# A change to a kernel

A Trainium2 kernel in raw Bass. Each change is traced through the code before it is run; then its result is given, and at the end why.

## The inputs

From the reference program:

~~~python
D_MODEL = 1024
BATCH = 1
SEQ = 256
DEPTH = 2
CTX_LEN = 256
GRID_W = 64
MLA_HEADS = 4
QK_NOPE = 64
QK_ROPE = 32
V_DIM = 64
Q_LORA = 256
KV_LORA = 128
ATTN_W = MLA_HEADS * V_DIM
Q_BLOCK = 128
ROPE_BASE = 10000.0
AXIS_DIM = QK_ROPE // 2
AXIS_FREQS = AXIS_DIM // 2
CONV_W = 256
CONV_K = 31
FOURIER_W = 256
FOURIER_GROUPS = 4
FOURIER_GDIM = FOURIER_W // FOURIER_GROUPS
SGU_W = 256
SGU_GROUPS = 4
SGU_GDIM = SGU_W // SGU_GROUPS
CHUNK = 128
MIX_W = ATTN_W + CONV_W + FOURIER_W + SGU_W
Q_OFF = 0
KV_OFF = Q_OFF + Q_LORA
ROPE_OFF = KV_OFF + KV_LORA
CONV_OFF = ROPE_OFF + QK_ROPE
FOUR_OFF = CONV_OFF + 2 * CONV_W
SGU_OFF = FOUR_OFF + FOURIER_W
GATE_OFF = SGU_OFF + 2 * SGU_W
IN_DIM = GATE_OFF + MIX_W
RMS_EPS = 1e-6
LN_EPS = 1e-5
N_MIX_HEADS = 16
HEAD_DIM = D_MODEL // N_MIX_HEADS
N_HEADS_DIL = 6
DILATED_PAIRS = ((128, 1), (512, 4), (2048, 16))
N_HEADS_DIFF = 4
DIFF_QK_DIM = HEAD_DIM // 2
N_HEADS_SB = 6
D_IN = sum(IN_SIZES)
D_FF = 2816
NORM_EPS = 1e-6
def setup_inputs(seed=0):
    out = dict(first_inputs(seed))
    for name, value in second_inputs(seed + 1).items():
        if name != "x":
            out[name + "_2"] = value
    return out
def setup_inputs(seed=0):
    import zlib
    import numpy as np
    out = dict(_drawn_inputs(seed))
    spreads = {}
    factors = {'ctx': 4.5,
     'b_ada': 3.865,
     'norm_g': 5.325,
     'q_norm_g': 8.0,
     'kv_norm_g': 8.0,
     'conv_b': 8.0,
     'conv_ln_g': 8.0,
     'conv_ln_b': 35.131,
     'b_pw': 25.939,
     'b_fourier': 23.341,
     'sgu_ln_g': 8.0,
     'sgu_ln_b': 8.0,
     'diff_subln_gain_2': 14.577}
    for name, (base, spread) in spreads.items():
        noise = np.random.default_rng([zlib.crc32(name.encode()), seed]).standard_normal(out[name].shape)
        drawn = base * np.exp(spread * noise) if base else spread * noise
        out[name] = __import__('jax').numpy.asarray(drawn.astype(out[name].dtype))
    for name, factor in factors.items():
        out[name] = (out[name] * factor).astype(out[name].dtype)
    return out
~~~

## The kernel

This version passes the check below. Parts that the changes do not touch are left out, as marked.

~~~python
from contextlib import ExitStack
import numpy as np
import concourse.bass as bass
from concourse import mybir
F32 = mybir.dt.float32
F32R = mybir.dt.float32r
ACT = mybir.ActivationFunctionType
ALU = mybir.AluOpType
AXX = mybir.AxisListType.X
P = 128
D = 1024
KD = D // P
T = 256
TT = 512
RMS_EPS = 1e-6
# ... lines 16 to 24 left out
FG_DIM = 64
# ... lines 26 to 31 left out
N_DIL, N_DIFF, N_SB = 6, 4, 6
FF = 2816
FFN_PAIRS = FF // (2 * P)
FFN_CHUNKS = FF // P
FFN_SLOTS = 3 * FFN_PAIRS
# ... lines 37 to 44 stand in the diff
        self.nc, self.ctx, self.table = nc, ctx, table
        self.sems, self.counts = {}, {}
    def sem(self, stage):
        if stage not in self.sems:
            self.sems[stage] = self.ctx.enter_context(self.nc.semaphore(stage))
        return self.sems[stage]
    def done(self, stage, *key):
        s = self.sem(stage)
        self.counts[stage] = self.counts.get(stage, 0) + 1
        self.table[(stage,) + key] = self.counts[stage]
        return s, 1
    def at(self, stage, *key):
        return self.sem(stage), self.table.get((stage,) + key, 1)
def constants():
# ... lines 59 to 66 left out
    scale = 1.0 / np.sqrt(T * FG_DIM)
# ... lines 68 to 127 left out
PROJ2, PB2 = [], {}
for s, (_, kind, blocks) in enumerate(MIX_SLOTS):
# ... lines 130 to 133 left out
for _, kind, blocks, _ in PROJ2:
# ... lines 135 to 139 left out
def program(nc, I, out, table):
    ctx = ExitStack()
    with ctx:
        def sb(name, shape, scope=ctx, dt=F32):
            return scope.enter_context(nc.sbuf_tensor(name, shape, dt))
        M = Marks(nc, ctx, table)
        done, at = M.done, M.at
# ... lines 147 to 151 left out
        X = sb("residual", [P, 2, D])
# ... lines 153 to 157 left out
        stat = sb("stat", [P, 64])
        eps = sb("eps", [P, 4])
        gain_row = sb("gain_row", [P, D])
        ytmp = sb("scaled_out", [P, 2, 512])
        norm_row, norm_diag = ytmp[:, 0, 0:T], ytmp[:, 1, 0:T]
        lam_in = sb("lambda_in", [P, 2, 128])
        lamv = sb("lambda", [P, 2, 8])
        first = ctx.enter_context(ExitStack())
# ... lines 166 to 203 left out
        U = carve(1024).rearrange("p (j n) -> p j n", j=2)
# ... lines 205 to 213 left out
        XN2 = sb("x_scaled_2", [P, 2, D])
# ... lines 215 to 218 left out
        hbuf = sb("hidden", [P, 2, T])
        sgate = sb("silu_gate", [P, 2, T])
        gsum = sb("gate_sum", [P, 2, T])
# ... lines 222 to 231 left out
        unread = sgate[:, :, :].rearrange("p a b -> p (a b)")
# ... lines 233 to 242 left out
        B = [ctx.enter_context(nc.psum_tensor(f"bank{i}", [P, 512], F32)) for i in range(8)]
        slot_loaded = [M.sem(f"slot{i}_loaded") for i in range(RING)]
        s_silu, s_h, s_hh, s_hl = (M.sem(n) for n in ("silu_ready", "hidden_ready", "hidden_high_ready", "hidden_low_ready"))
        s_added, s_gate, s_up = M.sem("gate_parts_added"), M.sem("gate_sum_ready"), M.sem("up_sum_ready")
        s_high, s_low, s_used = (M.sem(n) for n in ("unit_high_ready", "unit_low_ready", "unit_used"))
# ... lines 248 to 258 left out
        def add(name, items):
# ... lines 260 to 282 left out
        SITES = [("ffn", 0), ("mix", 0), ("ffn", 1), ("ffn", 2), ("mix", 1), ("ffn", 3)]
        for kind, n in SITES:
# ... lines 285 to 291 left out
        UNITS2, unit_base = [], []
        for kind, n in SITES:
# ... lines 294 to 323 left out
        def step(v, j, per):
            return v if j is None else j * per + v
        def y_out(i, t, hf):
            return (s_used, unit_base[i + 1]) if (t, hf) == (1, 1) else at("y_ready", "site", i, t, hf)
        def unit_source(U):
            n, half, kind = UNITS2[U]
# ... lines 330 to 357 left out
        def _(sp):
# ... lines 359 to 376 left out
            def ffn(idx):
# ... lines 378 to 406 left out
        def _(pool):
# ... lines 408 to 486 left out
        def _(act):
# ... lines 488 to 527 left out
            def layer(L):
# ... lines 529 to 609 left out
                for j in range(2):
                    act.wait_ge(*at("conv_centred", L, j))
                    A(sq[:, j, 0:nq], cacc[:, j, 0:nq], ACT.Square).then_inc(*done("conv_square", L, j))
# ... lines 613 to 615 left out
                A(stat[:, 40:40 + nq // P], stat[:, 33:33 + 2 * (nq // P):2], ACT.Sqrt, bias=eps[:, 1:2]).then_inc(*done("v_root", L))
                act.wait_ge(*at("conv_var", L))
                act.wait_ge(*at("q_latent", L, 1))
                A(rq[:, 0, 0:nq], B[5][:, 0:nq], ACT.Sqrt, bias=eps[:, 1:2], scale=1.0 / 256).then_inc(*done("conv_root", L))
                gate_silu(3)
                gate_silu(4)
                for q in range(2):
                    act.wait_ge(*at("conv_normalised", L, q))
                    A(csg[:, q, 0:nq], cacc[:, q, 0:nq], ACT.Silu, scale=vT[:, L, R_CLG + q:R_CLG + q + 1], bias=vT[:, L, R_CLB + q:R_CLB + q + 1]).then_inc(*done("conv_act", L, q))
# ... lines 625 to 644 left out
                def weights(i):
                    seg, h, par = UNITS[i] + (i % 2,)
                    keys = TT if seg == 0 else T
                    for qt in range(2):
                        act.wait_ge(*at("neg_max", L, seg, h, qt))
                        A(Pm[par][:, qt, 0:keys], B[qt][:, 0:keys], ACT.Exp, bias=stat[:, 16 + 2 * par + qt:17 + 2 * par + qt], accum_out=stat[:, 20 + 2 * par + qt:21 + 2 * par + qt]).then_inc(*done("exp_ready", L, seg, h, qt))
# ... lines 651 to 656 left out
                UNITS = [(seg, h) for seg in range(nq // T) for h in range(HEADS)]
# ... lines 658 to 678 left out
            def high(U, j=None):
                act.wait_ge(*at_slot(UNITS2[U][0], j))
                if U >= SPLIT:
                    act.wait_ge(s_used, step(U - SPLIT + 1, j, 6))
                A(unit_in(WH, U), unit_source(U), ACT.Copy).then_inc(s_high, 1)
            layer(0)
            layer(1)
            A(stat[:, 60:61], eps[:, 0:1], ACT.Sqrt)
            act.wait_ge(*at("attn", 1, 0, 1))
            for unit in range(EARLY):
                high(unit)
            for t in range(2):
                for hf in range(2):
                    cut = slice(hf * 512, (hf + 1) * 512)
                    act.wait_ge(*x_half(1, t, hf))
                    A(XN2[:, t, cut], X[:, t, cut], ACT.Square, accum_out=stat[:, 2 * t + hf:2 * t + hf + 1]).then_inc(*done("final_squares", t, hf))
                    if hf == 0:
                        act.wait_ge(*at("final_squares", t, 0))
# ... lines 697 to 730 stand in the diff
                    if SITES[i][0] == "ffn":
                        act.wait_ge(*at("eps_scaled", i))
                    for hf in range(2):
                        act.wait_ge(*y_out(i, t, hf))
                        A(unread, B[4 + 2 * t + hf][:, :], ACT.Square, accum_out=stat[:, 32 + 2 * t + hf:33 + 2 * t + hf]).then_inc(*done("y_squares", i, t, hf))
                        if hf == 0:
                            act.wait_ge(*at("y_squares", i, t, 0))
                            A(stat[:, 36 + t:37 + t], stat[:, 32 + 2 * t:33 + 2 * t], ACT.Identity, bias=e, scale=by).then_inc(*done("y_squares", i, t, "scaled"))
                    act.wait_ge(*at("y_squares", i, t, 1))
                    A(stat[:, 38 + t:39 + t], stat[:, 33 + 2 * t:34 + 2 * t], ACT.Sqrt, bias=stat[:, 36 + t:37 + t], scale=by).then_inc(*done("y_root", i, t))
            def ffn(i, n):
                f0 = n * FFN_CHUNKS
                def silu(par, ready, free):
                    act.wait_ge(s_gate, ready)
                    if free is not None:
                        act.wait_ge(s_h, free)
                    A(sgate[:, par, :], gsum[:, par, :], ACT.Silu).then_inc(s_silu, 1)
                def hidden_high(par, ready, used, j=None):
                    act.wait_ge(s_h, ready)
                    if used is not None:
                        act.wait_ge(s_used, step(used + 1, j, 6))
                    A(HBH[:, par, :], hbuf[:, par, :], ACT.Copy).then_inc(s_hh, 1)
# ... lines 753 to 758 stand in the diff
                hidden_high(1, f0 + 2, None)
                high(a + 8)
                high(a + 9)
                high(a + 10)
                last_pair = a + 5 + 6 * (FFN_PAIRS - 2)
                def pair(a, f, j=None):
                    split = [U for U in range(a + 6, a + 12) if U < last_pair + 5]
                    for U in split[0:1]:
                        high(U, j)
                    silu(0, step(f + 1, j, 2), step(f - 1, j, 2))
                    hidden_high(0, step(f + 1, j, 2), a - 1, j)
                    for U in split[1:4]:
                        high(U, j)
                    silu(1, step(f + 2, j, 2), step(f, j, 2))
                    hidden_high(1, step(f + 2, j, 2), a + 2, j)
                    for U in split[4:]:
                        high(U, j)
# ... lines 776 to 791 left out
            def mix(i, n):
                u0 = unit_base[i]
                def projected(first, end):
                    for unit, kind, blocks, tiles in PROJ2[first:end]:
                        if 1 not in tiles:
                            continue
                        for q in range(len(blocks)):
                            high(u0 + unit + q + SPLIT)
# ... lines 800 to 809 left out
                def fractions(*heads):
# ... lines 811 to 813 left out
                    for h in heads:
                        act.wait_ge(*at("z_part", "abs", n, h))
                        A(ZE[:, h, :], ZE[:, h, :], ACT.Exp, scale=-1.0).then_inc(*done("z_part", "exp", n, h))
# ... lines 817 to 839 left out
                projected(18, 20)
                fractions(2, 3)
                projected(20, 22)
                act.wait_ge(*at("ob_sum", n))
                A(unread, B[4][:, :], ACT.Copy).then_inc(*done("ob_part", "copied", n))
                fractions(4, 5)
                for h in range(N_SB):
                    act.wait_ge(*at("z_part", "exp", n, h))
                    A(ZE[:, h, :], ZE[:, h, :], ACT.Ln, bias=1.0).then_inc(*done("z_part", "ln", n, h))
                projected(22, 24)
                act.wait_ge(*at("ob_part", "copied", n))
                A(unread, unread, ACT.Sqrt, bias=eps[:, 0:1]).then_inc(*done("ob_part", "root", n))
                for h in range(N_SB):
                    if h == 4:
                        high(u0 + 30)
                        high(u0 + 31)
# ... lines 856 to 862 stand in the diff
                if i == 1:
                    for m in range(2):
                        act.wait_ge(*at("lambda_part", "sums", m))
                        A(lamv[:, m, 2:4], lamv[:, m, 0:2], ACT.Exp).then_inc(*done("lambda_exp", m))
                (ffn if kind == "ffn" else mix)(i, n)
                site_tail(i)
        @block.vector
        def _(dve):
            TS, STT, TTn, CP = dve.tensor_scalar, dve.scalar_tensor_tensor, dve.tensor_tensor, dve.tensor_copy
            dve.wait_ge(*at("vec_transposed"))
            CP(vT[:, :, :], B[0][:, 0:384].rearrange("p (b n) -> p b n", b=3)).then_inc(*done("vec_T", 0))
            def scale_rows(site, tiles):
                for t in tiles:
                    dve.wait_ge(*at("rms_ready", *site, t))
                    dve.reciprocal(stat[:, 12 + t:13 + t], stat[:, 8 + t:9 + t]).then_inc(*done("inverse", "rms", *site, t))
                    dve.wait_ge(*at("inverse", "rms", *site, t))
                    if site == ("b1", 1):
                        dve.wait_ge(*at("y_ready", "b1", 0, 3 if t == 3 else 2, 1))
                    TS(XN(t), xt(t), stat[:, 12 + t:13 + t], None, ALU.mult).then_inc(*done("x_scaled", *site, t))
            def biased(m, b0, b1, stage):
                c = 64 * m + 2 * b0
                TTn(ada[:, m, b0:b1, :], B[7][:, c:c + 2 * (b1 - b0)].rearrange("p (b v) -> p b v", v=2), vT[:, m, b0:b1].unsqueeze(2).to_broadcast([P, b1 - b0, 2]), ALU.add).then_inc(*done(stage, m))
            def modulation(L):
# ... lines 886 to 893 left out
                STT(adag[:, :, :], ada[:, L, 8:16, :], 1.0, vT[:, L, R_NORM:R_NORM + 8].unsqueeze(2).to_broadcast([P, 8, 2]), ALU.add, ALU.mult).then_inc(*done("ada_ready", L))
            def split_low(u):
                dve.wait_ge(*at("first_high", "weight", u))
                TTn(first_low(u), first_raw(u), first_high(u).bitcast(F32), ALU.subtract).then_inc(*done("first_low", "weight", u))
            def branch_low(b):
                dve.wait_ge(*at("first_high", "branch", b))
                TTn(SGL[:, b, :], SG[:, b, :], SGH[:, b, :].bitcast(F32), ALU.subtract).then_inc(*done("first_low", "branch", b))
            def layer(L):
# ... lines 902 to 908 left out
                for c in range(1, KD, 2):
                    dve.wait_ge(*at("x_T", "b1", L, c))
                    TS(hT[:, c, 0:T], B[XB[L][c]][:, 0:T], adag[:, c, 0:1], ada[:, L, c, 0:1], ALU.mult, ALU.add)
                    TS(hT[:, c, T:TT], B[XB[L][c]][:, T:TT], adag[:, c, 1:2], ada[:, L, c, 1:2], ALU.mult, ALU.add).then_inc(*done("hT_ready_dve", "b1", L, c))
                    if L == 0 and c == 1:
                        split_low(1)
                    if L == 0:
                        for q in (c - 1, c):
                            dve.wait_ge(*at("first_high", "input", q))
                            dve.wait_ge(*at("hT_ready_act" if q % 2 == 0 else "hT_ready_dve", "b1", 0, q))
                            TTn(hL[:, q, :], hT[:, q, :], hH[:, q, :].bitcast(F32), ALU.subtract).then_inc(*done("first_low", "input", q))
# ... lines 920 to 936 left out
                TTn(krot[NOPE:QK, 0:T], B[6][NOPE:QK, 0:T], rcos, ALU.mult).then_inc(*done("key_rope", "cos", L))
                CP(krot[NOPE:QK, T:TT], B[6][NOPE:QK, T:TT]).then_inc(*done("key_rope", "copied", L))
                TTn(ropet[NOPE:QK, 0:T], B[7][NOPE:QK, 0:T], rsin, ALU.mult).then_inc(*done("key_rope", "sin", L))
                dve.wait_ge(*at("key_rope", "cos", L))
                dve.wait_ge(*at("key_rope", "sin", L))
                TTn(krot[NOPE:QK, 0:T], krot[NOPE:QK, 0:T], ropet[NOPE:QK, 0:T], ALU.add).then_inc(*done("key_rope", "ready", L))
# ... lines 943 to 1026 left out
                UNITS = [(seg, h) for seg in range(nq // T) for h in range(HEADS)]
                def row_max(i):
                    seg, h, par = UNITS[i] + (i % 2,)
                    for qt in range(2):
                        dve.wait_ge(*at("scores", L, seg, h, qt))
                        dve.reduce_max(stat[:, 16 + 2 * par + qt:17 + 2 * par + qt], B[qt][:, 0:TT if seg == 0 else T], AXX, negate=True).then_inc(*done("neg_max", L, seg, h, qt))
                def row_scale(i):
                    seg, h, par = UNITS[i] + (i % 2,)
# ... lines 1035 to 1037 left out
                    dve.reciprocal(stat[:, 24 + 2 * par:26 + 2 * par], stat[:, 20 + 2 * par:22 + 2 * par]).then_inc(*done("inverse", "p", L, seg, h))
                    dve.wait_ge(*at("inverse", "p", L, seg, h))
                    for qt in range(2):
                        TS(Pm[par][:, qt, 0:keys], Pm[par][:, qt, 0:keys], stat[:, 24 + 2 * par + qt:25 + 2 * par + qt], None, ALU.mult).then_inc(*done("p_ready", L, seg, h, qt))
                def gated_heads(p):
# ... lines 1043 to 1046 left out
                    TTn(sl, src, sl, ALU.mult).then_inc(*done("attn_ready", L, seg, j))
# ... lines 1048 to 1071 left out
                for t in range(nt):
                    for hf in range(2):
# ... lines 1074 to 1079 left out
                        TTn(ytmp[:, hf, :], B[YB[L][t, hf]][:, :], GB[:, t // 2, hf * 512:(hf + 1) * 512], ALU.mult).then_inc(*done("out_scaled", "b1", L, t, hf))
                        if (t, hf) in ADDED[L]:
                            x = xt(t)[:, hf * 512:(hf + 1) * 512]
                            dve.wait_ge(*at("out_scaled", "b1", L, t, hf))
                            TTn(x, x, ytmp[:, hf, :], ALU.add).then_inc(*done("x_added", L, t, hf))
# ... lines 1085 to 1088 left out
            def conv_steps(L):
                nseg = 2 if L == 0 else 1
                for k in range(CONV_K):
                    for j in range(2):
# ... lines 1093 to 1095 left out
                        if k == 0:
                            dve.wait_ge(*at("glu_ready", L, j))
                            TS(accv, src, w, vT[:, L, R_CB + j:R_CB + j + 1], ALU.mult, ALU.add).then_inc(*done("conv_tap", L, j, k))
                        else:
                            dve.wait_ge(*at("conv_tap", L, j, k - 1))
                            STT(accv, src, w, accv, ALU.mult, ALU.add).then_inc(*done("conv_tap", L, j, k))
                    yield
            def low(U, j=None):
                dve.wait_ge(s_high, step(U + 1, j, 6))
                TTn(unit_in(WL, U), unit_source(U), unit_in(WH, U).bitcast(F32), ALU.subtract).then_inc(s_low, 1)
            layer(0)
            layer(1)
            dve.wait_ge(M.sem("final_loaded"), 16)
            for t in range(2):
                dve.wait_ge(*at("final_root", t))
                dve.reciprocal(stat[:, 12 + t:13 + t], stat[:, 8 + t:9 + t]).then_inc(*done("inverse", "final", t))
                dve.wait_ge(*at("inverse", "final", t))
                for hf in range(2):
                    cut = slice(hf * 512, (hf + 1) * 512)
                    STT(X[:, t, cut], X[:, t, cut], stat[:, 12 + t:13 + t], gain_row[:, cut], ALU.mult, ALU.mult).then_inc(*done("final_scaled", t, hf))
            def lambdas():
                dve.wait_ge(M.sem("base_loaded"), 64)
                for m in range(2):
                    for q in range(2):
                        last = dve.tensor_tensor_reduce(out=S2[:, m, q * 32:q * 32 + 32], in0=lam_in[:, m, q * 64:q * 64 + 32], in1=lam_in[:, m, q * 64 + 32:q * 64 + 64], scale=1.0, scalar=0.0, op0=ALU.mult, op1=ALU.add, accum_out=lamv[:, m, q:q + 1])
                    last.then_inc(*done("lambda_part", "sums", m))
                for m in range(2):
                    init = LAM_INIT[m]
                    dve.wait_ge(*at("lambda_exp", m))
                    STT(lamv[:, m, 4:5], lamv[:, m, 3:4], init, lamv[:, m, 2:3], ALU.subtract, ALU.subtract).then_inc(*done("lambda_part", "ready", m))
                    TS(lamv[:, m, 5:6], vT[:, 2, R_SUB + m:R_SUB + m + 1], 1.0 - init, None, ALU.mult).then_inc(*done("lambda_part", "gain", m))
            def site_norm(i):
                for c in range(KD):
# ... lines 1129 to 1145 stand in the diff
                    dve.wait_ge(M.sem("gain_loaded"), 16 * (i + 1))
                    cut = slice(hf * 512, (hf + 1) * 512)
                    TTn(XN2[:, t, cut], B[4 + 2 * t + hf][:, :], gain_row[:, cut], ALU.mult).then_inc(*done("y_gained", i, t, hf))
                def update(t):
                    dve.wait_ge(*at("y_root", i, t))
# ... lines 1151 to 1153 left out
                    for hf in range(2):
                        cut = slice(hf * 512, (hf + 1) * 512)
                        dve.wait_ge(*at("y_gained", i, t, hf))
                        STT(X[:, t, cut], XN2[:, t, cut], sc, X[:, t, cut], ALU.mult, ALU.add).then_inc(*done("x_new", i, t, hf))
                for t in range(2):
                    gained(t, 0)
                    gained(t, 1)
# ... lines 1161 to 1185 stand in the diff
                low(a + 7)
                hidden_low(1, f0 + 2)
                low(a + 8)
                low(a + 9)
                low(a + 10)
# ... lines 1191 to 1207 stand in the diff
                with dve.Fori(0, FFN_PAIRS - 3) as j:
                    pair(a + 5, f0 + 2, j)
                pair(a + 5 + 6 * (FFN_PAIRS - 3), f0 + FFN_CHUNKS - 4)
                a, f = last_pair, f0 + FFN_CHUNKS - 2
                gate_sum(0, a + 1, f + 1)
# ... lines 1213 to 1221 stand in the diff
                hidden_low(1, f + 2)
                for U in ahead[2:]:
# ... lines 1224 to 1230 stand in the diff
                        src = B[PB2["v", b]][:, :].rearrange("p (t b n) -> p t b n", t=2, b=2)
                        dst = FV[:, :, :].rearrange("p t (b n) -> p t b n", n=P)[:, :, b:blocks[1] + 1:blocks[1] - b, :]
                        for t in range(2):
                            last = TS(dst[:, t], src[:, t], stat[:, 12 + t:13 + t], None, ALU.mult)
                        last.then_inc(*done("v2_ready", n, b))
# ... lines 1236 to 1248 stand in the diff
                    if u >= 2:
                        dve.wait_ge(*at("exp2_ready", n, u - 2))
                    for qt, (a, w) in enumerate(((0, P), (P, T))):
                        last = dve.tensor_tensor_reduce(out=S2[:, u % 2, a:a + w], in0=B[u % 2][:, a:a + w], in1=alibi[:, hd, a:a + w], scale=-1.0, scalar=-NEG, op0=ALU.add, op1=ALU.min, accum_out=stat[:, 16 + 2 * (u % 2) + qt:17 + 2 * (u % 2) + qt])
                    last.then_inc(*done("neg_max2", n, u))
                def unit_norm(u):
# ... lines 1255 to 1258 left out
                    if second:
                        TS(stat[:, 58:60], stat[:, 54 + 2 * (u % 2):56 + 2 * (u % 2)], lamv[:, n, 4:5], None, ALU.mult).then_inc(*done("lambda_part", "scaled", n, u))
                        dve.wait_ge(*at("lambda_part", "scaled", n, u))
                        dve.wait_ge(*at("p2_ready", n, u - 1))
                        for qt, (a, w) in enumerate(((0, P), (P, T))):
                            last = STT(SS[:, u % 4, a:a + w], SS[:, u % 4, a:a + w], stat[:, 58 + qt:59 + qt], SS[:, (u - 1) % 4, a:a + w], ALU.mult, ALU.add)
# ... lines 1265 to 1268 left out
                def split_out(b, src, stage):
                    CP(HH[:, b, :], src).then_inc(*done("o_part", n, "high", b))
                    dve.wait_ge(*at("o_part", n, "high", b))
                    TTn(HL[:, b, :], src, HH[:, b, :].bitcast(F32), ALU.subtract).then_inc(*done(stage, n, b))
# ... lines 1273 to 1280 left out
                def softplus(h):
                    dve.wait_ge(*at("z_part", "ln", n, h))
                    if h < 4:
                        STT(ZP[:, h, :], B[Z_BANK[h]][:, 0:384], 0.0, ZE[:, h, :], ALU.max, ALU.add).then_inc(*done("softplus_ready", n, h))
                    else:
                        dve.wait_ge(*at("z_positive", n, h))
                        TTn(ZP[:, h, :], ZP[:, h, :], ZE[:, h, :], ALU.add).then_inc(*done("softplus_ready", n, h))
                def log_weight(h):
                    dve.wait_ge(*at("z_less_sum", n, h))
                    STT(ZE[:, h, :], B[h % 4][:, 0:384], 0.0, gap, ALU.min, ALU.add).then_inc(*done("log_weight", n, h))
                def normed(b):
                    dve.wait_ge(*at("ob_part", "root", n))
                    dve.reciprocal(sgate[:, b, :], sgate[:, b, :]).then_inc(*done("ob_inverse", n, b))
                    dve.wait_ge(*at("ob_inverse", n, b))
                    dve.wait_ge(*at("lambda_part", "gain", n))
                    STT(OB2[:, b, :], OB2[:, b, :], lamv[:, n, 5:6], sgate[:, b, :], ALU.mult, ALU.mult).then_inc(*done("o_part", n, "normed", b))
                    dve.wait_ge(*at("o_part", n, "normed", b))
                    split_out(3 + b, OB2[:, b, :], "o_ready")
                def kept(b):
                    dve.wait_ge(*at("ob_ready", n, b))
                    dve.wait_ge(s_used, u0 + 24)
                    split_out(b, OB[:, b, :], "o_ready")
# ... lines 1303 to 1340 stand in the diff
                log_weight(0)
                log_weight(1)
                softplus(4)
                softplus(5)
# ... lines 1345 to 1347 left out
                low(u0 + 28)
                low(u0 + 29)
                normed(0)
                log_weight(4)
                log_weight(5)
                normed(1)
                stick(0)
                low(u0 + 30)
# ... lines 1356 to 1367 stand in the diff
        def _(pe):
            mm, tr = pe.matmul, pe.transpose
            readers = {b: [] for b in range(8)}
            def hand_over(b, *reads):
                old, readers[b] = readers[b], list(reads)
                return old
# ... lines 1374 to 1415 left out
            def layer(L):
# ... lines 1417 to 1682 left out
                UNITS = [(seg, h) for seg in range(nq // T) for h in range(HEADS)]
# ... lines 1684 to 1782 left out
            def site_norm(i):
                def warm(count):
                    for _ in range(count):
                        mm(B[0][:, :], ident, KB[:, 0:512], start=True, stop=True)
                def turned(t, chunks):
                    for c in chunks:
                        half = c // 6
                        if t == 0 and half == 0:
                            for r in hand_over(X_BANK[c], ("input_ready", i, c if c < 4 else c + 2)):
                                pe.wait_ge(*at(*r))
                        pe.wait_ge(*(at("x_new", i - 1, t, c // 4) if i else at("final_scaled", t, c // 4)))
                        last = tr(B[X_BANK[c]][:, half * T + t * P:half * T + (t + 1) * P], X[:, t, c * P:(c + 1) * P], ident)
                        if t and (c < 4 or half):
                            last.then_inc(*done("x_T", "site", i, c if c < 4 else c - 2))
                for r in hand_over(0):
                    pe.wait_ge(*at(*r))
                warm(1 if i else WARM)
                turned(0, (0, 1, 2, 3))
                warm(1)
                turned(0, (4, 5, 6, 7))
                turned(1, (0, 1, 2, 3, 4, 6, 5, 7))
# ... lines 1804 to 1813 left out
            def feature_major(o, U, site=None):
                for k in range(KD):
                    if site is not None:
                        input_part(site, k)
                    last = three(o, lambda x: unit_in(W[x], U)[:, k, :], lambda y: H[y][:, k, :], k == 0, k == KD - 1)
                return last
# ... lines 1820 to 1826 left out
            def ffn(i, n):
                f0 = n * FFN_CHUNKS
                def gate_up(par, U, free, j=None, site=None):
                    if free is not None:
                        pe.wait_ge(s_h, free)
                    for q in range(2):
                        pe.wait_ge(s_low, step(U + q + 1, j, 6))
                        wide_product(B[2 * par + q], U + q, site if q == 0 else None).then_inc(s_used, 1)
                def down_row(par, U, t, first, final):
                    for hf in range(2):
                        last = three(B[4 + 2 * t + hf][:, :], lambda x: HB[x][:, par, t * P:(t + 1) * P], lambda y: W[y][:, U % SPLIT, hf * 512:(hf + 1) * 512], first, final)
                        if final and (t, hf) != (1, 1):
                            last.then_inc(*done("y_ready", "site", i, t, hf))
                    return last
                def down(par, U, ready, first, j=None):
                    pe.wait_ge(s_hl, ready)
                    pe.wait_ge(s_low, step(U + 1, j, 6))
                    for t in range(2):
                        last = down_row(par, U, t, first, False)
                    last.then_inc(s_used, 1)
                a = unit_base[i]
                for r in hand_over(0) + hand_over(1):
                    pe.wait_ge(*at(*r))
                gate_up(0, a, f0 if n else None, None, i)
                norm_sum(i)
                for r in hand_over(2) + hand_over(3):
                    pe.wait_ge(*at(*r))
# ... lines 1854 to 1860 stand in the diff
                    gate_up(0, a, step(f - 1, j, 2), j)
                    down(1, a + 2, step(f, j, 2), False, j)
                    gate_up(1, a + 3, step(f, j, 2), j)
                    down(0, a + 5, step(f + 1, j, 2), False, j)
                with pe.Fori(0, FFN_PAIRS - 3) as j:
                    pair(a + 5, f0 + 2, j)
# ... lines 1867 to 1873 stand in the diff
                        pe.wait_ge(s_hl, f + 1 + par)
                        pe.wait_ge(s_low, a + 6 + par)
                        last = down_row(par, a + 5 + par, t, False, par == 1)
                        if t:
                            last.then_inc(s_used, 1)
            def mix(i, n):
                u0 = unit_base[i]
                def product(unit, kind, blocks, tiles):
                    U, b = u0 + unit, blocks[0]
                    if kind == "qk":
                        for r in hand_over(PB2[kind, b], ("qk_ready", n, b)):
                            pe.wait_ge(*at(*r))
                        pe.wait_ge(s_low, U + 1)
                        feature_major(B[PB2[kind, b]][:, 0:T], U, i if unit == 0 else None).then_inc(s_used, 1)
                    else:
                        if 0 in tiles:
                            for r in hand_over(PB2[kind, b], ("v2_ready", n, b)):
                                pe.wait_ge(*at(*r))
                        pe.wait_ge(s_low, U + 2)
                        wide = [w[:, U % SPLIT:U % SPLIT + 2, :].rearrange("p u (k n) -> p k u n", k=8) for w in W]
                        for t in tiles:
                            o = B[PB2[kind, b]][:, t * T:(t + 1) * T].rearrange("p (u n) -> p u n", u=2)
                            for k in range(KD):
                                last = three(o, lambda x: H[x][:, k, t * P:(t + 1) * P], lambda y: wide[y][:, k], k == 0, k == KD - 1)
                        if 1 in tiles:
                            last.then_inc(s_used, 2)
# ... lines 1900 to 1978 left out
                def out_rows(k, tiles=(0, 1)):
                    U = u0 + 24 + k
                    pe.wait_ge(s_low, U + 1)
                    pe.wait_ge(*at("o_ready", n, k))
                    for t in tiles:
                        for hf in range(2):
                            last = three(B[4 + 2 * t + hf][:, :], lambda x: H[x][:, k, t * P:(t + 1) * P], lambda y: W[y][:, U % SPLIT, hf * 512:(hf + 1) * 512], k == 0, k == KD - 1)
                            if k == KD - 1 and (t, hf) != (1, 1):
                                last.then_inc(*done("y_ready", "site", i, t, hf))
                    if 1 in tiles:
                        last.then_inc(s_used, 1)
# ... lines 1990 to 2026 left out
                for b in range(2):
                    last = mm(B[4][:, b * T:(b + 1) * T], heads2, sgate[:, b, :], start=True, stop=True)
                last.then_inc(*done("ob_sum", n))
                z((4, 5), Z_BANK[4:6], SEEN)
                products(22, 24)
# ... lines 2032 to 2038 stand in the diff
                out_rows(1)
                z((4, 5), (0, 1), AGAIN)
                less_sums(4, 5)
                out_rows(2)
# ... lines 2043 to 2053 left out
            for i, (kind, n) in enumerate(SITES):
# ... lines 2055 to 2089 left out
~~~

## The check

Each version is built for the chip and then run in the instruction-level simulator with its race detector on. The run must end, and the outputs must be finite and agree with the reference within bounds. A version can fail by a data race, a semaphore race, a deadlock, NaN or inf, wrong values, a read of memory that it has not written, or a refusal by the build. The simulator fills memory that was never written with NaN and refuses most reads of bytes that still belong to an earlier tile. The race detector takes semaphore waits and drains, with what follows from them, as order. Queue order serves between TensorE's matmuls and transposes, except in the row-tile case below; on another engine it does not order a compute instruction's write after an earlier compute instruction's read, whatever the distance. It also counts as data races, when nothing orders them, two engines on one PSUM bank and 32-partition quadrant, reads included; two matmuls from different row tiles of one tiling mode into one bank and quadrant; and two Pool instructions in which different Q7 cores both read or both write the same 16 partitions, the cores being counted from each operand's start partition. A wait on an engine's compute instruction covers its earlier compute instructions. Most reads of SBUF or PSUM bytes last written under another tensor's name are refused, padding included.

## Change 1, to the kernel above

~~~diff
--- before.py
+++ after.py
@@ -37,8 +37,8 @@
 NEG = -1.0e30
 RING = 3
 SPLIT = 6
-EARLY = 3
-WARM = 12
+EARLY = 4
+WARM = 6
 X_BANK = (4, 5, 2, 3, 6, 7, 6, 7)
 class Marks:
     def __init__(self, nc, ctx, table):
@@ -697,34 +697,29 @@
                         A(stat[:, 28 + t:29 + t], stat[:, 2 * t:2 * t + 1], ACT.Identity, bias=eps[:, 0:1], scale=1.0 / D).then_inc(*done("final_squares", t, "scaled"))
                 act.wait_ge(*at("final_squares", t, 1))
                 A(stat[:, 8 + t:9 + t], stat[:, 2 * t + 1:2 * t + 2], ACT.Sqrt, bias=stat[:, 28 + t:29 + t], scale=1.0 / D).then_inc(*done("final_root", t))
-            def x_mean(i, t):
+            def x_square(i, t, hf):
+                act.wait_ge(*(at("x_new", i - 1, t, hf) if i else at("final_scaled", t, hf)))
+                A(XN2[:, t, hf * 512:(hf + 1) * 512], X[:, t, hf * 512:(hf + 1) * 512], ACT.Square, accum_out=stat[:, 2 * t + hf:2 * t + hf + 1]).then_inc(*done("sum_squares", "site", i, t, hf))
+            def site_norm(i):
                 for hf in range(2):
-                    act.wait_ge(*(at("x_new", i - 1, t, hf) if i else at("final_scaled", t, hf)))
-                    A(unread, X[:, t, hf * 512:(hf + 1) * 512], ACT.Square, accum_out=stat[:, 2 * t + hf:2 * t + hf + 1]).then_inc(*done("sum_squares", "site", i, t, hf))
-                    act.wait_ge(*at("sum_squares", "site", i, t, hf))
-                    if hf == 0:
-                        A(stat[:, 4 + t:5 + t], stat[:, 2 * t:2 * t + 1], ACT.Identity, bias=eps[:, 0:1], scale=1.0 / D).then_inc(*done("sum_squares", "site", i, t, "scaled"))
-                act.wait_ge(*at("sum_squares", "site", i, t, "scaled"))
-                A(stat[:, 6 + t:7 + t], stat[:, 2 * t + 1:2 * t + 2], ACT.Identity, bias=stat[:, 4 + t:5 + t], scale=1.0 / D).then_inc(*done("x_mean", i, t))
-            def site_norm(i):
-                x_mean(i, 0)
+                    x_square(i, 0, hf)
                 for c in range(KD):
                     act.wait_ge(*at("x_T", "site", i, c if c < 4 else 4 + c % 2))
                     if c >= 6:
                         act.wait_ge(*at("input_ready", i, c - 2))
                     half = c // 6
                     A(HH[:, c, :], B[X_BANK[c]][:, half * T:(half + 1) * T], ACT.Copy, scale=vT[:, 2, R_PRE + 8 * i + c:R_PRE + 8 * i + c + 1]).then_inc(*done("input_high", i, c))
-                high(unit_base[i] + 3)
-                x_mean(i, 1)
-                for t in range(2):
-                    act.wait_ge(*at("x_mean", i, t))
+                for hf in range(2):
+                    x_square(i, 1, hf)
+                act.wait_ge(*at("x_mean", "ready", i))
                 A(stat[:, 8:10], stat[:, 6:8], ACT.Sqrt).then_inc(*done("rms_ready", "site", i))
+                high(unit_base[i] + 4)
                 if SITES[i][0] == "ffn":
                     A(stat[:, 60:61], eps[:, 0:1], ACT.Silu)
-                high(unit_base[i] + 4)
                 act.wait_ge(*at("norm_sum", i))
                 A(norm_row, B[4][:, 0:T], ACT.Copy).then_inc(*done("norm_row", i))
-                high(unit_base[i] + 5)
+                if SITES[i][0] == "mix":
+                    high(unit_base[i] + 5)
             def site_tail(i):
                 for t in range(2):
                     e, by = (stat[:, 10 + t:11 + t], 4.0 / D) if SITES[i][0] == "ffn" else (eps[:, 0:1], 1.0 / D)
@@ -753,6 +748,7 @@
                 a = unit_base[i]
                 silu(0, f0 + 1, f0 if n else None)
                 hidden_high(0, f0 + 1, None)
+                high(a + 5)
                 silu(1, f0 + 2, f0 if n else None)
                 high(a + 6)
                 high(a + 7)
@@ -856,7 +852,7 @@
                     act.wait_ge(*at("log_weight", n, h))
                     A(ZP[:, h, :], ZE[:, h, :], ACT.Exp).then_inc(*done("weight_ready", n, h))
                 A(stat[:, 60:61], eps[:, 0:1], ACT.Sqrt)
-                for U in range(u0 + 32, u0 + 35):
+                for U in range(u0 + 32, u0 + 32 + EARLY):
                     high(U)
             for i, (kind, n) in enumerate(SITES):
                 site_norm(i)
@@ -1129,17 +1125,22 @@
                     half = c // 6
                     dve.wait_ge(*at("input_high", i, c))
                     STT(HL[:, c, :], B[X_BANK[c]][:, half * T:(half + 1) * T], vT[:, 2, R_PRE + 8 * i + c:R_PRE + 8 * i + c + 1], HH[:, c, :].bitcast(F32), ALU.mult, ALU.subtract).then_inc(*done("input_ready", i, c))
-                low(unit_base[i] + 3)
+            def inverse(i):
+                for t in range(2):
+                    for hf in range(2):
+                        dve.wait_ge(*at("sum_squares", "site", i, t, hf))
+                TTn(stat[:, 6:8], stat[:, 0:4:2], stat[:, 1:4:2], ALU.add).then_inc(*done("x_mean", "sum", i))
+                dve.wait_ge(*at("x_mean", "sum", i))
+                TS(stat[:, 6:8], stat[:, 6:8], 1.0 / D, eps[:, 0:1], ALU.mult, ALU.add).then_inc(*done("x_mean", "ready", i))
+                if SITES[i][0] == "ffn":
+                    dve.wait_ge(*at("x_mean", "ready", i))
+                    TS(stat[:, 10:12], stat[:, 6:8], 4 * RMS_EPS, None, ALU.mult).then_inc(*done("eps_scaled", i))
                 dve.wait_ge(*at("rms_ready", "site", i))
                 dve.reciprocal(stat[:, 12:14], stat[:, 8:10]).then_inc(*done("inverse", "rms", "site", i))
                 dve.wait_ge(*at("inverse", "rms", "site", i))
                 for t in range(2):
                     last = TS(norm_diag[:, t * P:(t + 1) * P], ident, stat[:, 12 + t:13 + t], None, ALU.mult)
                 last.then_inc(*done("norm_diag", i))
-                if SITES[i][0] == "ffn":
-                    TS(stat[:, 10:12], stat[:, 6:8], 4 * RMS_EPS, None, ALU.mult).then_inc(*done("eps_scaled", i))
-                for unit in range(4, SPLIT):
-                    low(unit_base[i] + unit)
             def site_tail(i):
                 def gained(t, hf):
                     dve.wait_ge(*at("y_squares", i, t, hf))
@@ -1161,25 +1162,38 @@
                     update(t)
             def ffn(i, n):
                 f0 = n * FFN_CHUNKS
-                def gate_sum(par, used, ready, j=None):
+                def gate_parts(par, used, j=None):
                     dve.wait_ge(s_used, step(used, j, 6))
                     dve.reduce_sum(gsum[:, par, :], B[2 * par][:, :].rearrange("p (h n) -> p n h", h=2), AXX).then_inc(s_added, 1)
-                    dve.wait_ge(s_added, ready)
+                def gate_scaled(par, ready, j=None):
+                    dve.wait_ge(s_added, step(ready - n, j, 2))
                     TTn(gsum[:, par, :], gsum[:, par, :], norm_row, ALU.mult).then_inc(s_gate, 1)
-                def product(par, used, ready, j=None):
+                def gate_sum(par, used, ready, j=None):
+                    gate_parts(par, used, j)
+                    gate_scaled(par, ready, j)
+                def up_parts(par, used, j=None):
                     dve.wait_ge(s_used, step(used, j, 6))
                     dve.reduce_sum(hbuf[:, par, :], B[2 * par + 1][:, :].rearrange("p (h n) -> p n h", h=2), AXX).then_inc(s_up, 1)
-                    dve.wait_ge(s_up, ready)
-                    dve.wait_ge(s_silu, ready)
+                def multiplied(par, ready, j=None):
+                    dve.wait_ge(s_up, step(ready - n, j, 2))
+                    dve.wait_ge(s_silu, step(ready, j, 2))
                     TTn(hbuf[:, par, :], hbuf[:, par, :], sgate[:, par, :], ALU.mult).then_inc(s_h, 1)
+                def product(par, used, ready, j=None):
+                    up_parts(par, used, j)
+                    multiplied(par, ready, j)
                 def hidden_low(par, ready):
                     dve.wait_ge(s_hh, ready)
                     TTn(HBL[:, par, :], hbuf[:, par, :], HBH[:, par, :].bitcast(F32), ALU.subtract).then_inc(s_hl, 1)
                 a = unit_base[i]
+                gate_parts(0, a + 1)
+                inverse(i)
+                up_parts(0, a + 2)
+                low(a + 4)
                 dve.wait_ge(*at("norm_row", i))
-                gate_sum(0, a + 1, f0 + 1)
-                product(0, a + 2, f0 + 1)
+                gate_scaled(0, f0 + 1)
+                multiplied(0, f0 + 1)
                 hidden_low(0, f0 + 1)
+                low(a + 5)
                 gate_sum(1, a + 3, f0 + 2)
                 low(a + 6)
                 product(1, a + 4, f0 + 2)
@@ -1191,17 +1205,17 @@
                 last_pair = a + 5 + 6 * (FFN_PAIRS - 2)
                 def pair(a, f, j=None):
                     split = [U for U in range(a + 6, a + 12) if U < last_pair + 5]
-                    gate_sum(0, a + 1, step(f + 1, j, 2), j)
+                    gate_sum(0, a + 1, f + 1, j)
                     for U in split[0:1]:
                         low(U, j)
-                    product(0, a + 2, step(f + 1, j, 2), j)
+                    product(0, a + 2, f + 1, j)
                     hidden_low(0, step(f + 1, j, 2))
                     for U in split[1:3]:
                         low(U, j)
-                    gate_sum(1, a + 4, step(f + 2, j, 2), j)
+                    gate_sum(1, a + 4, f + 2, j)
                     for U in split[3:4]:
                         low(U, j)
-                    product(1, a + 5, step(f + 2, j, 2), j)
+                    product(1, a + 5, f + 2, j)
                     hidden_low(1, step(f + 2, j, 2))
                     for U in split[4:]:
                         low(U, j)
@@ -1213,9 +1227,12 @@
                 product(0, a + 2, f + 1)
                 hidden_low(0, f + 1)
                 low(a + 5)
-                gate_sum(1, a + 3, f + 2)
+                dve.wait_ge(s_used, a + 3)
+                TTn(gsum[:, 1, :], B[2][:, 0:T], norm_row, ALU.mult).then_inc(s_gate, 1)
                 low(a + 6)
-                product(1, a + 4, f + 2)
+                dve.wait_ge(s_used, a + 4)
+                dve.wait_ge(s_silu, f + 2)
+                TTn(hbuf[:, 1, :], B[3][:, 0:T], sgate[:, 1, :], ALU.mult).then_inc(s_h, 1)
                 ahead = range(a + 7, min(len(UNITS2), a + 7 + EARLY))
                 for U in ahead[:2]:
                     low(U)
@@ -1224,7 +1241,8 @@
                     low(U)
             def mix(i, n):
                 u0 = unit_base[i]
-                def evicted(unit, kind, blocks):
+                def evicted(k):
+                    unit, kind, blocks, _ = PROJ2[k]
                     b = blocks[0]
                     if kind == "v":
                         dve.wait_ge(s_used, u0 + unit + 2)
@@ -1236,13 +1254,6 @@
                     else:
                         dve.wait_ge(s_used, u0 + unit + 1)
                         STT(FQ[:, b, :], B[PB2["qk", b]][:, 0:T], QKSC[b], norm_row, ALU.mult, ALU.mult).then_inc(*done("qk_ready", n, b))
-                def projected(first, end):
-                    for unit, kind, blocks, tiles in PROJ2[first:end]:
-                        if 1 not in tiles:
-                            continue
-                        evicted(unit, kind, blocks)
-                        for q in range(len(blocks)):
-                            low(u0 + unit + q + SPLIT)
                 def unit_bias(u):
                     hd = u if u < N_DIL else N_DIL + (u - N_DIL) // 2
                     dve.wait_ge(*at("scores2", n, u))
@@ -1303,38 +1314,74 @@
                 def stick(b):
                     dve.wait_ge(*at("attn3", n, 2 * b + 1))
                     split_out(5 + b, B[SB_OUT[b]][:, 0:T], "o_ready")
+                inverse(i)
                 dve.wait_ge(*at("norm_row", i))
-                projected(0, 4)
+                evicted(0)
+                evicted(1)
+                low(u0 + 4)
+                low(u0 + 5)
+                evicted(2)
+                low(u0 + 6)
+                evicted(3)
+                low(u0 + 7)
                 if n == 0:
                     dve.wait_ge(M.sem("alibi_loaded"), 16)
+                    lambdas()
                 dve.wait_ge(*at("lambda_part", "ready", n))
                 pair(0)
-                projected(4, 6)
+                low(u0 + 8)
+                low(u0 + 9)
+                evicted(4)
+                evicted(5)
+                low(u0 + 10)
                 pair(1)
-                projected(6, 8)
+                low(u0 + 11)
+                evicted(7)
+                low(u0 + 12)
                 pair(2)
                 head_out(0)
-                projected(8, 10)
+                low(u0 + 13)
+                evicted(8)
+                evicted(9)
+                low(u0 + 14)
                 head_out(1)
                 pair(3)
-                projected(10, 12)
+                low(u0 + 15)
+                evicted(11)
+                low(u0 + 16)
                 pair(4)
                 head_out(2)
-                projected(12, 14)
+                low(u0 + 17)
+                evicted(12)
+                evicted(13)
+                low(u0 + 18)
                 pair(5)
-                projected(14, 16)
+                low(u0 + 19)
+                evicted(15)
+                low(u0 + 20)
                 pair(6)
                 head_out(3)
-                projected(16, 20)
+                low(u0 + 21)
+                evicted(16)
+                evicted(17)
+                low(u0 + 22)
+                low(u0 + 23)
+                evicted(18)
+                evicted(19)
+                low(u0 + 24)
                 head_out(4)
-                projected(20, 22)
+                low(u0 + 25)
+                evicted(20)
+                evicted(21)
+                low(u0 + 26)
                 for h in (4, 5):
                     dve.wait_ge(*at("z_part", "abs", n, h))
                     TS(ZP[:, h, :], B[Z_BANK[h]][:, 0:384], 0.0, None, ALU.max).then_inc(*done("z_positive", n, h))
+                low(u0 + 27)
                 softplus(0)
                 softplus(1)
                 kept(0)
-                evicted(*PROJ2[23][:3])
+                evicted(23)
                 softplus(2)
                 softplus(3)
                 kept(1)
@@ -1356,12 +1403,10 @@
                 low(u0 + 31)
                 stick(1)
                 stick(2)
-                for U in range(u0 + 32, u0 + 35):
+                for U in range(u0 + 32, u0 + 32 + EARLY):
                     low(U)
             for i, (kind, n) in enumerate(SITES):
                 site_norm(i)
-                if i == 1:
-                    lambdas()
                 (ffn if kind == "ffn" else mix)(i, n)
                 site_tail(i)
         @block.tensor
@@ -1854,7 +1899,7 @@
                 gate_up(1, a + 2, f0 if n else None)
                 for t in range(2):
                     for hf in range(2):
-                        for r in hand_over(4 + 2 * t + hf, ("x_new", i, t, hf)):
+                        for r in hand_over(4 + 2 * t + hf, ("y_gained", i, t, hf)):
                             pe.wait_ge(*at(*r))
                 down(0, a + 4, f0 + 1, True)
                 def pair(a, f, j=None):
@@ -1867,7 +1912,10 @@
                 pair(a + 5 + 6 * (FFN_PAIRS - 3), f0 + FFN_CHUNKS - 4)
                 a, f = a + 5 + 6 * (FFN_PAIRS - 2), f0 + FFN_CHUNKS - 2
                 gate_up(0, a, f - 1)
-                gate_up(1, a + 2, f)
+                pe.wait_ge(s_h, f)
+                for q in range(2):
+                    pe.wait_ge(s_low, a + 3 + q)
+                    feature_major(B[2 + q][:, 0:T], a + 2 + q).then_inc(s_used, 1)
                 down(1, a + 4, f, False)
                 for t in range(2):
                     for par in range(2):
@@ -2032,7 +2080,7 @@
                 less_sums(0, 1)
                 for t in range(2):
                     for hf in range(2):
-                        for r in hand_over(4 + 2 * t + hf, ("x_new", i, t, hf)):
+                        for r in hand_over(4 + 2 * t + hf, ("y_gained", i, t, hf)):
                             pe.wait_ge(*at(*r))
                 out_rows(0)
                 less_sums(2, 3)
~~~

### Trace

1. Hunks in order.
- Constants: EARLY 3 to 4, WARM 12 to 6.
- ACT `site_norm`: `x_square` writes XN2 and stat 0:4; the mean leaves ACT; `high(base+3)` goes; `high(base+4)` follows the Sqrt; `high(base+5)` stays only for mix.
- ACT ffn gains `high(a + 5)`. The ACT mix tail splits EARLY units.
- DVE `site_norm`: the end moves to `inverse(i)`, and lows 3 to 5 leave.
- DVE ffn: `gate_parts`, `gate_scaled`, `up_parts`, `multiplied`, with waits on s_added and s_up lowered by n.
- Pair calls pass an unstepped ready. The last par-1 chunk reads B[2] and B[3] directly.
- DVE mix: `projected` becomes an explicit list of `evicted` and `low`; `lambdas()` moves inside mix; the tail uses EARLY.
- PE: banks 4 to 7 are handed over with y_gained; the last par-1 products use `feature_major`.

2. Does EARLY = 4 keep unit counts whole? For ffn, earlier splits cover base+0 to +3, then +4 in `site_norm` and +5 in `ffn`. DVE has low(a+4), low(a+5) to match. In the ffn tail, last_pair = base+59, so `ahead` starts at base+66, the next base. The fourth unit is last_pair+10, and its high waits for s_used >= last_pair+5, which `down(1, a + 4, f, False)` supplies. The DVE splits of units 0 to 3 before site 0, and the ACT ffn tail, are in left-out lines; nothing is assumed beyond the count that the passing version must have had.

3. Is x_square's write into XN2 ordered? The earlier reader is the update STT, which increments x_new(i-1,t,hf); `act.wait_ge(*(at("x_new", i - 1, t, hf) ...` waits for exactly that. At an ffn site the later writer is `gained`, behind y_squares, a later ACT instruction. At site 0 the wait is on final_scaled, which follows final_root. That closes it on both sides at an ffn site.

4. The mean. `stat[:, 0:4:2]` is columns 0 and 2, `stat[:, 1:4:2]` is 1 and 3, so the sums belong to t = 0 and 1. The in-place TS waits for "sum", eps_scaled waits for "ready", and ACT's Sqrt waits for "ready". The operands are SBUF fp32, with one immediate and one [P,1] pointer; the Vector page of the Trainium skill describes both kinds of scalar. Column 6:8 was last read by ACT's Sqrt and by eps_scaled in an earlier site, both behind x_new. No fault here.

5. Semaphore s_added. Each ffn now increments it 21 times, since the last par-1 chunk skips reduce_sum. For n = 1, the first chunk waits 22+1-1 = 22 = 21+1. Inside the loop at j = 0, ready is f0+3, so the wait is f0+3-n; at j = 4 it is f0+11-n. The last par-0 chunk waits f0+21-n = 21n+21. s_up has the same count. s_gate and s_h still get 22 increments, the last from the direct TTn instructions.

6. Last chunk data. `feature_major(B[2 + q][:, 0:T], a + 2 + q)` runs over all eight k, giving the whole sum in 256 columns. `pe.wait_ge(s_h, f)` protects B[2] and B[3] from the readers of chunk f. DVE waits for s_used a+3 and a+4. The hbuf[:,1] overwrite comes after DVE's own waits on s_added and s_up for f+1, whose instructions are later than hidden_low(1,f), so that read is covered.

7. ffn start order. `gate_parts(0, a + 1)` precedes `inverse(i)`. PE issues gate_up(0,a) before `norm_sum(i)`, so s_used a+1 and a+2 need no norm. gate_up(1,a+2) needs s_low a+4, from the early units. Then low(a+4) needs high(a+4), which follows the Sqrt that DVE's mean has released. low(a+5) follows hidden_low(0), while high(a+5) follows hidden_high(0). No cycle at an ffn site.

8. Banks 4 to 7: y_gained marks the last read of each bank, since update reads XN2 and not the bank, and y_squares is awaited by `gained`. The weaker handover is enough.

9. Mix at i = 1, n = 0. ACT's queue: site_norm(1), ending in `high(unit_base[i] + 4)` and, for mix, `high(unit_base[i] + 5)`. With u0 = 66, units through 71 are split and s_high stands at 72. Next on ACT, unchanged:
`if i == 1: ... act.wait_ge(*at("lambda_part", "sums", m))`
and only afterwards `mix(i, n)`, whose `projected` issues `high(u0 + unit + q + SPLIT)`, the first being u0+6.

10. DVE's queue at the same site: site_norm(1), inverse, norm_row, evicted(0), evicted(1), low(u0+4), low(u0+5), evicted(2), low(u0+6), evicted(3), low(u0+7), then `if n == 0:` alibi wait and `lambdas()`. Can low(u0+6) proceed? It does `dve.wait_ge(s_high, step(U + 1, j, 6))`, that is s_high >= u0+7 = 73. ACT has given 72, and the 73rd comes from high(u0+6) behind the lambda wait. The first "sums" increment is in `lambdas()`, behind low(u0+6).

11. Can another increment break the circle? s_high is incremented in the printed code only by `high`, on ACT. "lambda_part" increments are all DVE ones, and the first is sums m=0; nothing of that stage precedes mix n=0. A smaller count from the left-out ffn tail would only leave s_high lower. In the old order `lambdas()` stood before mix on DVE, so ACT's wait was met. The circle is new.

12. Rest of the mix list. Evicted entries skip 6, 10, 14, 22, four entries consistent with a v product's first tile: 16 qk units plus 4 pairs make 24. Lows 4 to 27 each appear once, then 28 to 31 and four ahead. PE's interleaving is partly left out, so its margins stay unverified, but they come later than site 1's start.

13. Forecast: ffn site 0 runs. At the first mix site ACT waits for lambda sums while DVE waits in low(u0+6) for ACT's next high. Both waits are unconditional and met on every schedule, before any wrong value could reach an output. A deadlock is expected.

Verdict before the run: it deadlocks (chance of passing: 3 in 100).

### Result

The version deadlocked.

~~~text
DeadlockException: Deadlock detected!
simulate(): machine quiescent with 12 timeline(s) still parked — deadlock:
  Core 0: ACT waits for DVE, DVE waits for ACT.
  The program has branches, so an instruction said to be still to come may never run.
  Core 0: ACT is stuck at I-1397 (Activation, kernel.py:862): lambda_part (Sem206) is 0 and must be >= 1. DVE I-11273 (ISA, kernel.py:1116) would add 1, but comes 7 instructions after I-3575, where DVE is stuck; 13 more instructions would add to it.
  Core 0: DVE is stuck at I-3575 (TensorTensor, kernel.py:1101): unit_high_ready (Sem110) is 72 and must be >= 73. ACT I-1402 (Activation, kernel.py:683) would add 1, but comes 3 instructions after I-1397, where ACT is stuck; 129 more instructions would add to it.
  Core 0: PL is stuck at I-552 (TensorTensor, kernel.py:476): ob_ready (Sem144) is 0 and must be >= 4. DVE 
~~~

## Trying a fix

Steps 10 and 11 found it: ACT's lambda_part wait (0, needs 1) and DVE's unit_high_ready wait (72, needs 73) are low(u0+6) and the late `lambdas()`. The sums must precede that low; moving the call behind low(u0+5) needs only highs ACT has already issued.

~~~diff
--- before.py
+++ after.py
@@ -1321,4 +1321,6 @@
                 low(u0 + 4)
                 low(u0 + 5)
+                if n == 0:
+                    lambdas()
                 evicted(2)
                 low(u0 + 6)
@@ -1327,5 +1329,4 @@
                 if n == 0:
                     dve.wait_ge(M.sem("alibi_loaded"), 16)
-                    lambdas()
                 dve.wait_ge(*at("lambda_part", "ready", n))
                 pair(0)
~~~

DVE reaches `lambdas()` with 72 highs, all ahead of ACT's lambda wait. The sums release both Exps, these release DVE, and ACT goes on to high(u0+6). Increment order within lambda_part stays the same, and S2 is still written before the first unit_bias. The remaining risk is the rest of the explicit `evicted` and `low` list against the partly omitted PE order, which this deadlock hid; the arithmetic elsewhere holds. Chance of passing: 80 in 100.

The patched version passed the check.

The run confirms that the call behind `low(u0 + 5)` ends the circle and that the whole version passes in the simulator; it was not run on a chip. No hunk was tested alone. The patch cures the fault. It gives up the place after `low(u0 + 7)`: DVE now waits for `lambda_exp` before `evicted(2)`. The cause's "are low(u0+6) and the late `lambdas()`" is crossed: `low(u0 + 6)` is DVE's wait, and `lambdas()` holds the increment that ACT lacks. "The sums must precede that low" holds only while ACT's lambda block stays ahead of the high for unit u0+6.

## Why change 1 failed

The rule comes from the code and the message: two in-order queues each wait for a later instruction of the other. In the passing kernel `if i == 1: lambdas()` stood before the mix call, so DVE gave the sums before it needed any split that ACT issues inside `mix`. The Trainium skill's debugging page names unsatisfiable semaphore waits as a cause of hangs, so a chip would hang too (not run).

The trace in hindsight. The forecast was right. Steps 9 and 10 decided it, and step 11 excluded another source of increments. Step 2 rested partly on left-out lines for units 0 to 3 and the ACT ffn tail, and step 12 left the TensorE interleaving open. The patched version's pass settles both for the simulator. It also passes with the lowered s_added and s_up waits, the XN2 scratch and the y_gained handover, which it keeps unchanged.

To carry over. When a block that holds an increment is moved down one engine's queue, list the increments it carries and check that nothing behind the waits for them supplies, directly or through another engine, a count that an instruction now placed ahead of the block needs.
